# A change to a kernel

A Trainium2 kernel in raw Bass. Each change is traced through the code before it is run; then its result is given, and at the end why.

## The inputs

From the reference program:

~~~python
D_MODEL = 1024
BATCH = 1
SEQ = 256
DEPTH = 2
GRID_W = 64
CTX_LEN = 256
EPS = 1e-6
ROPE_THETA = 10000.0
Q_BLOCK = 128
FOURIER_WIDTH = D_MODEL // 4
FOURIER_GROUPS = 4
FOURIER_GROUP_DIM = FOURIER_WIDTH // FOURIER_GROUPS
DIFF_WIDTH = D_MODEL - FOURIER_WIDTH
DIFF_HEAD_DIM = 64
DIFF_V_DIM = 2 * DIFF_HEAD_DIM
DIFF_HEADS = DIFF_WIDTH // DIFF_V_DIM
IN_WIDTH_EVEN = 3 * DIFF_WIDTH + FOURIER_WIDTH
ATTN_SCALE = DIFF_HEAD_DIM ** -0.5
LAMBDA_STD = 0.1
CONV_WIDTH = 31
D_FF = -(-8 * D_MODEL // (3 * 256)) * 256
N_A_LAYERS = DEPTH // 2
N_B_LAYERS = DEPTH - N_A_LAYERS
D_RNN = D_MODEL
RG_HEADS = 4
RG_BLOCK = D_RNN // RG_HEADS
CONV_W = 4
RG_C = 8.0
HEAD_DIM = 128
N_HEADS = D_MODEL // HEAD_DIM
D_ATT = N_HEADS * HEAD_DIM
MOBA_BLOCK = 256
MOBA_TOPK = 3
Q_CHUNK = 16
NEG_INF = -1e30
_drawn_inputs = setup_inputs
def setup_inputs(seed=0):
    out = dict(first_inputs(seed))
    for name, value in second_inputs(seed + 1).items():
        if name != "x":
            out[name + "_2"] = value
    return out
def setup_inputs(seed=0):
    import zlib
    import numpy as np
    out = dict(_drawn_inputs(seed))
    spreads = {}
    factors = {'ev_lambda_q2': 8.0,
     'od_pw1_b': 8.0,
     'od_dw_b': 6.042,
     'od_ln_g': 3.55,
     'od_ln_b': 7.726,
     'od_pw2_b': 5.187,
     'norm_g_2': 5.685,
     'rg_conv_b_2': 7.574,
     'rg_b_a_2': 8.0,
     'rg_b_x_2': 8.0,
     'kv_norm_g_2': 8.0,
     'kv_mod_b_2': 8.0,
     'final_norm_g_2': 2.795}
    for name, (base, spread) in spreads.items():
        noise = np.random.default_rng([zlib.crc32(name.encode()), seed]).standard_normal(out[name].shape)
        drawn = base * np.exp(spread * noise) if base else spread * noise
        out[name] = jnp.asarray(drawn.astype(out[name].dtype))
    for name, factor in factors.items():
        out[name] = (out[name] * factor).astype(out[name].dtype)
    return out
~~~

## The kernel

This version passes the check below. Parts that the changes do not touch are left out, as marked.

~~~python
from contextlib import ExitStack
import concourse.bass as bass
from concourse import mybir
F32 = mybir.dt.float32
R32 = mybir.dt.float32r
BF16 = mybir.dt.bfloat16
ALU = mybir.AluOpType
ACT = mybir.ActivationFunctionType
AX_X = mybir.AxisListType.X
P = 128
D = 1024
KT = D // P
S = 256
NT = S // P
EPS = 1e-6
# ... lines 16 to 22 left out
RG_CONV = 4
RG_C = 8.0
A_HEADS = 8
UNIT = 2048
N_LAND = 6
N_SPLIT = 3
N_ALAND = 2
ADA0 = 8
def landing(u):
# ... lines 32 to 37 stand in the diff
JOBS = list(range(2, 20))
GATES = {0: "out", 3: "ffn0", 6: "pw2", 9: "ffn1", 12: "rg_out", 17: "att_out"}
ROW_ONLY = (0, 3, 9, 17)
SPREADS = ["out", "ffn0", "pw2", "pw2b", "ffn1", "rg_out", "att_out"]
BIASES_IN = {0: 1, 3: 4, 6: 4, 9: 5, 12: 7, 17: 7}
LOADS = ["out", "ffn0", "pw2b", "pw2", "ffn1", "rg_out", "att_out"]
# ... lines 44 to 51 left out
STAGES = [("in", 10), ("out", 4), ("ffn0", 3 * FCH), ("pw1", 8), ("pw2", 4), ("ffn1", 3 * FCH),
          ("rg_in", 8), ("rg_out", 4), ("kv", 8), ("att_in", 8), ("att_out", 4)]
BASE = {}
_n = 0
for _name, _count in STAGES:
    BASE[_name] = _n
# ... lines 58 to 72 left out
            places.append(order[u % N_SPLIT])
    return places
PLACE = _places()
# ... lines 76 to 83 stand in the diff
     ("ev_subln_g", 1)],
]
COL = {}
for _g, _rows in enumerate(ROW_GROUPS):
# ... lines 88 to 91 left out
FIRST_HALF = {"ss": NT, "ms": 1, "rstd": 1, "xn": NT}
SPLIT = {"full": KT, "hi": KT, "lo": KT}
TILED = {"ss": 2 * NT, "ms": NT, "rstd": NT, "xn": NT, "tr": NT * KT, "full": NT * 4, "act_full": NT * 4, "hi": NT * KT,
         "lo": NT * KT}
RESCALED = {"ss": 2 * NT, "ms": NT, "rstd": NT, "xn": NT}
PRODUCT = {"part": 2}
LN_DVE_HI = (2, 5, 8, 11, 14)
STEPS = [("n_x", {**FIRST_HALF, "tr": KT, "full": 4, "hi": 4, "lo": 4}),
         ("n_ctx", {**FIRST_HALF, "tr": KT, "act_full": 4, "hi": 4, "lo": 4}),
         ("n_x2", {"tr": KT, "full": 4, "hi": 4, "lo": 4}), ("n_ctx2", {"tr": KT, "act_full": 4, "hi": 4, "lo": 4}),
         ("sub", {"ss": 12, "ms": 2, "rstd": 2, "xn": 2 * NT, "tr": 2 * HEADS, "full": HEADS, "hi": HEADS, "lo": HEADS}),
         ("out", PRODUCT), ("n_ffn0", TILED), ("ffn0", {"part": 3}), ("n_pw1", TILED),
         ("ln", {"full": 2 * KT, "hi": 2 * KT - len(LN_DVE_HI), "lo": 2 * KT}), ("pw2", PRODUCT),
# ... lines 105 to 111 stand in the diff
for _stage, _adds in STEPS:
    for _kind, _count in _adds.items():
        STEPS_BEFORE[_kind, _stage] = _seen.get(_kind, 0)
# ... lines 115 to 126 left out
def at(base, i=None, step=0):
    return base if i is None else i * step + base
def build(nc, t_in, out):
    with ExitStack() as ctx:
        sems = {}
        def sem(name):
            if name not in sems:
                sems[name] = ctx.enter_context(nc.semaphore(name))
            return sems[name]
        def seen(kind, stage, n):
            return sem(kind), STEPS_BEFORE[kind, stage] + n
        ARENA = 16640
        def place(name, shape, offset, dtype=F32):
            return nc.alloc_sbuf_tensor_at(name, shape, dtype, offset=ARENA + offset)
        KB = 1024
        w_land = [place(f"w_land{i}", [P, UNIT], 8 * KB * i) for i in range(N_LAND)]
        BIG = 116 * KB
# ... lines 144 to 149 left out
        xT_hi = place("xT_hi", [P, KT, S], 164 * KB, R32)
        xT_lo = place("xT_lo", [P, KT, S], 172 * KB, R32)
        x = place("x", [P, NT, D], 180 * KB)
        S1 = 188 * KB
        xn = place("xn", [P, NT, D], S1)
# ... lines 155 to 167 left out
        pcol = small("pcol", [P, 3 * P])
        mcol = small("mcol", [P, 20 * KT])
        mcol_ctx = small("mcol_ctx", [P, 2 * KT])
# ... lines 171 to 179 left out
        a_col = small("a_col", [P, KT])
        b_col = small("b_col", [P, KT])
        ss = small("ss", [P, 12])
        ms = small("ms", [P, 12])
        rstd = small("rstd", [P, 12])
# ... lines 185 to 204 left out
        prow = place("prow", [P, 3, P], 112 * KB)
        ctx_x = place("ctx_x", [P, NT, D], BIG)
        ctx_full = place("ctx_full", [P, KT, S], BIG + 18 * KB)
# ... lines 208 to 213 stand in the diff
        ctxT_hi = place("ctxT_hi", [P, KT, S], BIG + 32 * KB, R32)
        ctxT_lo = place("ctxT_lo", [P, KT, S], BIG + 40 * KB, R32)
        qT = place("qT", [P, HEADS, S], BIG)
# ... lines 217 to 258 left out
        RUP = S + RG_CONV - 1
# ... lines 260 to 288 left out
        bank = [ctx.enter_context(nc.psum_tensor(f"bank{i}", [P, 512], F32)) for i in range(8)]
        COLS = bank[7]
        GATED = bank[6][:, :].rearrange("p (k s) -> p k s", k=2)
        JOB_ROWS = {1: bank[5], 2: bank[5], 9: bank[4]}
        landed = [sem(f"w_landed{i}") for i in range(N_LAND)]
        a_landed = [sem(f"a_landed{i}") for i in range(N_ALAND)]
        s_hi, s_lo, s_used = sem("w_hi"), sem("w_lo"), sem("w_used")
# ... lines 296 to 301 left out
        def kview(w, n=None):
            return w.rearrange("(k p) n -> p k n", p=P)
        def pc(name, k=0, n=1):
            return pcol[:, COL[name] + k:COL[name] + k + n]
# ... lines 306 to 309 left out
        def _(sp):
            def load_item(n, parts, i=None):
                if 6 <= n < 10:
                    sp.wait_ge(sem("ada0_used"), n - 5)
                elif 10 <= n < 12:
                    sp.wait_ge(s_lo, n - 9)
                elif 12 <= n < 16:
                    sp.wait_ge(sem("ada0_used"), n - 7)
                elif n >= 16:
                    sp.wait_ge(s_lo, at(n - N_LAND - ADA0 + 1, i, 6))
                slot = n % N_LAND
                for view, src in parts(w_land[slot]):
                    sp.dma_start(view, src).then_inc(landed[slot], 16)
            def load_unit(u, parts, i=None):
                load_item(landing(u), parts, i)
            def cols_half(w, col, j):
                def parts(land):
                    v = land[:, :].rearrange("p (k n) -> p k n", k=4)
                    return [(v[:, 2 * h:2 * h + 2, :],
                             kview(w)[:, 4 * j + 2 * h:4 * j + 2 * h + 2, bass.ds(col, 512)]) for h in range(2)]
                return parts
            def cols_pair(wa, ca, wb, cb, j):
                def parts(land):
                    v = land[:, :].rearrange("p (k n) -> p k n", k=4)
                    return [(v[:, :, 256 * h:256 * h + 256], kview(w)[:, 4 * j:4 * j + 4, bass.ds(c, 256)])
                            for h, (w, c) in enumerate(((wa, ca), (wb, cb)))]
                return parts
            def rows_pair(w, row, col=0):
                def parts(land):
                    v = land[:, :].rearrange("p (k n) -> p k n", k=2)
                    return [(v[:, h, :], w[bass.ds(row + h * P, P), col:col + D]) for h in range(2)]
# ... lines 341 to 346 stand in the diff
                    return [(v[:, :, g, :], kview(ada[0])[:, 2 * a:2 * a + 2, bass.ds(g * D + 512 * h, 512)]) for g in range(2)]
# ... lines 348 to 359 stand in the diff
                        load_item(6 + a, ada_half(a, 1))
                load_unit(u, in_cols[c](j))
            def load_dense(stage, w, n_cols):
# ... lines 363 to 365 left out
            def load_ffn(layer, loops):
# ... lines 367 to 371 left out
                for n in loops:
                    with sp.Fori(0, n) as i:
# ... lines 374 to 396 left out
            for n, (t, cols) in enumerate(pieces):
                sp.wait_ge(sem("result"), n + 1)
                sp.dma_start(out[0, t * P:(t + 1) * P, cols], xn[:, t, cols]).then_inc(sem("stored"), 16)
            sp.wait_ge(sem("stored"), 16 * len(pieces))
        @block.gpsimd
        def _(pool):
            pool.memset(silu_pad[:, :, :], 0.0).then_inc(sem("filled"), 1)
# ... lines 404 to 406 left out
            pool.memset(eps_col[:, :], EPS).then_inc(sem("filled"), 1)
            pool.wait_ge(sem("filled"), 3)
            def pow_half(stage, n):
                pool.wait_ge(*seen("ms", stage, 1))
                pool.tensor_tensor(rstd[:, 0:n], ms[:, 0:n], neg_half[:, 0:n], ALU.pow).then_inc(sem("rstd"), 1)
            def pow_heads(part, a, b):
                pool.wait_ge(*seen("ms", "sub", part))
                pool.tensor_tensor(rstd[:, a:b], ms[:, a:b], neg_half[:, a:b], ALU.pow).then_inc(sem("rstd"), 1)
            def pow_tiles(stage, ts=range(NT)):
                for t in ts:
                    pool.wait_ge(*seen("ms", stage, t + 1))
                    pool.tensor_tensor(rstd[:, t:t + 1], ms[:, t:t + 1], neg_half[:, t:t + 1], ALU.pow).then_inc(sem("rstd"), 1)
            def load_job(q, w, col, units=range(4), i=None):
                for j in units:
                    a = 4 * q + j
                    if a >= N_ALAND:
                        pool.wait_ge(s_step, at(2 * (a - N_ALAND) + 2, i, 8))
                    pool.dma_start(a_land[j % 2][:, :].rearrange("p (k n) -> p k n", k=2),
                                   kview(w)[:, 2 * j:2 * j + 2, bass.ds(col, D)]).then_inc(a_landed[j % 2], 16)
# ... lines 426 to 429 left out
            def gate_rows(q):
                pool.wait_ge(sem("row_bias_in"), 64 * BIASES_IN[q])
                if q in (6, 12):
                    pool.wait_ge(sem("rows_kept"), 3 if q == 6 else 8)
                    rows = kept_rows[:, 512:768]
                else:
                    pool.wait_ge(s_rows, rows_upto(q))
                    rows = job_rows[:, :]
                pool.tensor_tensor(rows, rows, row_bias[q][:, :], ALU.add).then_inc(sem("gate_rows"), 1)
                store_rows(GATES[q], rows)
            def store_rows(name, rows):
                pool.wait_ge(sem("gate_rows"), SPREADS.index(name) + 1)
                for g in range(4):
                    pool.dma_start(gate_dram[name][0:1, 256 * g:256 * g + 256], rows[32 * g:32 * g + 1, :]).then_inc(sem("gate_out"), 16)
            def load_gate(name, dst):
                pool.wait_ge(sem("gate_out"), gate_stored("pw2b" if name == "pw2" else name))
                pool.dma_start(dst[:, :], gate_dram[name][0:1, :].broadcast_to([P, D])).then_inc(sem("gate_in"), 16)
            ada_b, mod_b = t_in["ada_b"], t_in["mod_b_2"]
            ada = [t_in["ada_w"][n] for n in range(2)]
# ... lines 449 to 455 stand in the diff
                    pool.wait_ge(sem("rot"), 16)
                    pool.dma_start(dft[:, :, :], t_in["k_dft"].rearrange("(t p) n -> p t n", p=P)).then_inc(sem("dft_in"), 16)
                load_job(q, ada[0], (q + 2) * D, range(2, 4))
            pool.wait_ge(sem("turn"), 12)
            load_bias(0, ada_b[0:1, 2 * D:3 * D])
            gate_rows(0)
            load_job(3, ada[0], 5 * D, range(2))
# ... lines 463 to 468 left out
            load_job(3, ada[0], 5 * D, (2,))
# ... lines 470 to 473 left out
            def load_row(name, dst, landed_sem):
# ... lines 475 to 477 left out
                pool.dma_start(dst[:, :], src[0:1, :].broadcast_to([P, D])).then_inc(sem(landed_sem), 16)
# ... lines 479 to 501 left out
            pool.wait_ge(sem("gate_rows"), SPREADS.index("pw2") + 1)
# ... lines 503 to 530 left out
            pool.wait_ge(s_used, BASE["ffn1"] + 1)
# ... lines 532 to 542 left out
            pool.tensor_tensor(rstd[:, 4:4 + NT], ms[:, 4:4 + NT], neg_half[:, 0:NT], ALU.pow).then_inc(sem("rstd"), 1)
# ... lines 544 to 564 left out
        @block.scalar
        def _(act):
            def split_hi(u, i=None):
# ... lines 568 to 574 stand in the diff
            def job_copy(q, i=None, kept=None):
                act.wait_ge(s_sums, at(q + 1, i, 1))
                if q >= 4:
                    act.wait_ge(s_cols, at(cols_upto(q - 1), i, 1))
# ... lines 579 to 583 left out
                if i is not None:
                    act.activation(kept_rows[:, bass.ds(i * 256, 256)], COLS[:, 256:512], ACT.Copy).then_inc(sem("rows_kept"), 1)
                if kept is not None:
                    act.activation(kept_rows[:, kept * 256:kept * 256 + 256], COLS[:, 256:512], ACT.Copy).then_inc(sem("rows_kept"), 1)
                act.activation(rows_of(q)[:, :], src[:, 256:512], ACT.Copy).then_inc(s_rows, 1)
            def norm_square(stage, src, junk):
                for t in range(NT):
                    act.activation(junk[:, t, :], src[:, t, :], ACT.Square,
                                   accum_out=ss[:, t:t + 1]).then_inc(sem("ss"), 1)
            def half_squares(stage, residual_steps, ns=range(2 * NT), tiles_first=False):
                for n in ns:
                    t, c = (n // 2, n % 2) if tiles_first else (n % 2, n // 2)
                    act.wait_ge(sem("xres"), residual_steps + n + 1)
                    if n >= 2:
                        act.wait_ge(*seen("ss", stage, n - 1))
                    if n >= 2 and stage == "n_rg":
                        act.wait_ge(sem("ss_final"), n - 1)
                    act.activation(sq_half[:, n % 2, :], x[:, t, 512 * c:512 * c + 512], ACT.Square,
                                   accum_out=ss[:, 2 * t + c:2 * t + c + 1]).then_inc(sem("ss"), 1)
            def full_hi(stage, full, hi, ks=range(KT), first=0):
                for n, k in enumerate(ks):
                    act.wait_ge(*seen("full", stage, first + n + 1))
# ... lines 606 to 612 stand in the diff
                act.activation(w_hi[PLACE[u]][:, cols], w_land[n % N_LAND][:, cols],
                               ACT.Copy).then_inc((sem("w_hi_half"), s_hi)[h], 1)
            def split_halves(u):
                for h in range(2):
                    split_half(u, h)
            def tile_hi(stage, full, hi, shift, banks, unit, residual_steps=None):
                def upper(t, k):
                    cols = slice(t * P, t * P + P)
                    act.wait_ge(*seen("tr", stage, KT * t + 8))
                    act.activation(full[:, k, cols], bank[banks[t][1]][:, P * (k - 4):P * (k - 4) + P], ACT.Identity,
                                   scale=a_col[:, k:k + 1], bias=mc(shift, k, 1)).then_inc(sem("act_full"), 1)
                for t in range(NT):
                    cols = slice(t * P, t * P + P)
# ... lines 626 to 630 left out
                    for k in range(KT):
                        if (t, k) == (0, 6) and residual_steps is not None:
                            half_squares(stage, residual_steps, (3,))
                        act.wait_ge(*(seen("full", stage, 4 * t + k + 1) if k < 4 else seen("act_full", stage, 4 * t + k - 3)))
                        act.activation(hi[:, k, cols], full[:, k, cols], ACT.Copy).then_inc(sem("hi"), 1)
                        if k < 4:
                            upper(t, k + 4)
            def rows(name, src, n, g, r):
                act.dma_start(prow[r:r + n, g, :], src).then_inc(sem(f"prow{g}"), 16)
            def as_rows(name):
                h = t_in[name]
                if len(h.shape) == 1:
                    return h.rearrange("(r p) -> r p", p=P)
                if len(h.shape) == 3:
                    h = h[0]
                return h.rearrange("a (r p) -> (a r) p", p=P)
# ... lines 647 to 655 stand in the diff
                    r += n
            load_rows(0)
            act.wait_ge(sem("filled"), 5)
            act.activation(silu_c[:, 0, 0:1], eps_col[:, :], ACT.Silu).then_inc(sem("silu_c"), 1)
            load_rows(1)
            act.wait_ge(sem("cols_in"), 1)
            act.wait_ge(sem("silu_c"), 1)
            act.activation(silu_c[:, :, :], pcol[:, COL["c"]:COL["c"] + 24].rearrange("p (c k) -> p c k", c=3),
                           ACT.Silu).then_inc(sem("silu_c"), 1)
            act.wait_ge(sem("filled"), 1)
            act.activation(silu_pad[:, :, 0:2], pcol[:, COL["c"]:COL["c"] + 16].rearrange("p (c k) -> p k c", c=2),
                           ACT.Silu).then_inc(sem("silu_pad"), 1)
            act.wait_ge(sem("x_in"), 16)
# ... lines 669 to 679 stand in the diff
                    act.wait_ge(*seen("tr", stage, 4 * (n // 2) + 4))
                    act.activation(ctx_full[:, k, :], bank[4 + n // 2][:, 256 * (k % 2):256 * (k % 2) + 256], ACT.Identity,
                                   scale=b_col[:, k:k + 1], bias=mcol_ctx[:, k:k + 1]).then_inc(sem("act_full"), 1)
# ... lines 683 to 694 stand in the diff
                r = 64 * (g % 2)
                act.dma_start(four_w[r:r + 64, g // 2, r:r + 64], t_in["ev_fourier_w"][0, g]).then_inc(sem("consts_in"), 16)
            ctx_operand("n_ctx", range(4))
            for n, name in enumerate(("ev_lambda_q1", "ev_lambda_k1", "ev_lambda_q2", "ev_lambda_k2")):
# ... lines 699 to 705 stand in the diff
            def turn_copy(dst, h0, nh, tok):
                n = turned[0]
                turned[0] += 1
                act.wait_ge(sem("turn"), n + 1)
                act.activation(dst[:, h0:h0 + nh, tok:tok + P],
                               bank[4 + n % 2][:, 0:nh * P].rearrange("p (h s) -> p h s", h=nh),
                               ACT.Copy).then_inc(sem("turn_out"), 1)
# ... lines 713 to 724 left out
            act.activation(four_g[:, :, :, :].rearrange("p c f n -> p (c f n)"), bank[4][:, :], ACT.Copy).then_inc(sem("four_gs"), 1)
# ... lines 726 to 731 left out
            for t in range(NT):
                act.activation(k_ctx[:, t, :], bank[6 + t][:, :], ACT.Copy).then_inc(sem("in_act"), 1)
# ... lines 734 to 742 left out
            for t in range(NT):
                act.activation(k_ctx[:, t, 0:256], bank[2 + t][:, 0:256], ACT.Copy).then_inc(sem("in_act"), 1)
                act.activation(v_tok[:, t, 0:256], bank[2 + t][:, 256:512], ACT.Copy).then_inc(sem("in_act"), 1)
# ... lines 746 to 765 left out
                               accum_out=ss[:, n:n + 1]).then_inc(sem("ss"), 1)
# ... lines 767 to 809 left out
                               bias=eps_col[:, 0:1]).then_inc(sem("rstd"), 1)
# ... lines 811 to 827 left out
            def spectrum_out(c):
                act.wait_ge(sem("spec_mm"), c + 1)
                dst = spec[:, c, :] if c < 4 else few_spec[:, :]
# ... lines 831 to 933 left out
            def rg_turned(c, func=ACT.Copy):
                act.wait_ge(sem("rg_in_turn"), c + 1)
                for g in range(2):
                    k = 4 * (c % 2) + 2 * g
                    dst = ru_pad[:, k:k + 2, RG_CONV - 1:RUP] if c < 2 else gT[:, k:k + 2, :]
# ... lines 939 to 1089 left out
        def _(dve):
            count = [0]
            def link(ins):
                count[0] += 1
                ins.then_inc(sem("dve_chain"), 1)
                dve.wait_ge(sem("dve_chain"), count[0])
            def split_lo(u, i=None):
                if u >= UNITS:
                    return
                n = landing(u)
                dve.wait_ge(s_hi, at(u + 1, i, 6))
                dve.tensor_tensor(w_lo[PLACE[u]][:, :], w_land[n % N_LAND][:, :],
                                  w_hi[PLACE[u]][:, :].bitcast(F32), ALU.subtract).then_inc(s_lo, 1)
# ... lines 1103 to 1118 left out
            def job_cols(q, i=None):
                v = JOBS[q]
                dve.wait_ge(s_red, at(cols_upto(q), i, 1))
                if i is None:
                    dst, bias = mcol[:, v * KT:v * KT + KT], pcol[:, v * KT + (32 if v >= V_MOD0 else 0):][:, 0:KT]
                else:
                    dst = mcol[:, bass.ds(i * KT + v * KT, KT)]
                    bias = pcol[:, bass.ds(i * KT + (v * KT + (32 if v >= V_MOD0 else 0)), KT)]
                turned = turned_rows(q).rearrange("p (b g r) -> p g b r", b=2, g=4)[:, :, :, 0]
                dve.tensor_tensor(dst.rearrange("p (g b) -> p g b", g=4), turned, bias.rearrange("p (g b) -> p g b", g=4),
                                  ALU.add).then_inc(s_cols, 1)
            def norm_stats(stage, src, dst, n=NT, width=D):
                dve.wait_ge(*seen("ss", stage, n))
                dve.tensor_scalar(ms[:, 0:n], ss[:, 0:n], 1.0 / width, EPS, ALU.mult, ALU.add).then_inc(sem("ms"), 1)
                dve.wait_ge(*seen("rstd", stage, 1))
                if dst is not None:
                    for t in range(NT):
                        dve.tensor_scalar(dst[:, t, :], src[:, t, :], rstd[:, t:t + 1], None, ALU.mult).then_inc(sem("xn"), 1)
            def mod_cols(g, v_scale):
                link(dve.scalar_tensor_tensor(out=a_col[:, :], in0=mc(v_scale), scalar=1.0, in1=g, op0=ALU.add, op1=ALU.mult))
# ... lines 1139 to 1153 left out
                    ins.then_inc(sem("full"), 1)
# ... lines 1155 to 1181 left out
            def tile_mean(stage, t, squares):
# ... lines 1183 to 1193 left out
                                             op0=ALU.mult, op1=ALU.add).then_inc(sem("ms"), 1)
                elif stage == "n_last":
                    dve.tensor_tensor(mean_sq, ss[:, 2 * t:2 * t + 1], ss[:, 2 * t + 1:2 * t + 2], ALU.add).then_inc(sem("ms"), 1)
                else:
                    link(dve.tensor_tensor(mean_sq, ss[:, 2 * t:2 * t + 1], ss[:, 2 * t + 1:2 * t + 2], ALU.add))
                    dve.tensor_scalar(mean_sq, mean_sq, 1.0 / D, EPS, ALU.mult, ALU.add).then_inc(sem("ms"), 1)
            def last_reciprocal(t):
                dve.wait_ge(*seen("rstd", "n_last", t + 1))
                link(dve.reciprocal(rstd[:, t:t + 1], last_std[:, t:t + 1]))
            def tile_normed(stage, t):
                dve.wait_ge(*seen("rstd", stage, t + 1))
                dve.tensor_scalar(xn[:, t, :], x[:, t, :], rstd[:, t:t + 1], None, ALU.mult).then_inc(sem("xn"), 1)
            def split_lo_half(u, h, ready):
                n = landing(u)
                cols = slice(UNIT // 2 * h, UNIT // 2 * h + UNIT // 2)
                dve.wait_ge(*ready)
                return dve.tensor_tensor(w_lo[PLACE[u]][:, cols], w_land[n % N_LAND][:, cols],
                                         w_hi[PLACE[u]][:, cols].bitcast(F32), ALU.subtract)
            def half_ready(u):
                return sem("w_hi_half"), HALVED.index(u) + 1
            def tile_operand(stage, full, hi, lo, shift, banks, between, unit, squares=2 * NT):
# ... lines 1215 to 1220 left out
                for n in range(NT * KT):
# ... lines 1222 to 1233 left out
                    if k < 4:
                        if k == 0:
                            dve.wait_ge(*seen("tr", stage, n + 4))
                        dve.tensor_scalar(full[:, k, t * P:t * P + P], bank[banks[t][0]][:, P * k:P * k + P],
                                          a_col[:, k:k + 1], mc(shift, k, 1), ALU.mult, ALU.add).then_inc(sem("full"), 1)
                    if k >= 1:
                        low(n - 1)
                    if n == KT + 5:
                        split_lo_half(unit, 1, (s_hi, unit + 1)).then_inc(s_lo, 1)
                low(NT * KT - 1)
            def rows_turned(g, src):
                dve.wait_ge(sem("prow_tr"), g + 1)
                n = sum(k for _, k in ROW_GROUPS[g])
                dve.tensor_copy(pcol[:, g * P:g * P + n], src[:, 0:n]).then_inc(sem("cols_in"), 1)
            dve.wait_ge(sem("ident_in"), 16)
# ... lines 1249 to 1269 stand in the diff
                stage, n = x_stage(k)
                dve.wait_ge(*seen("tr", stage, 4 * (n // 2) + 4))
                dve.tensor_scalar(xfull[:, k, :], bank[4 + n // 2][:, 256 * (k % 2):256 * (k % 2) + 256], a_col[:, k:k + 1],
                                  mc(0, k, 1), ALU.mult, ALU.add).then_inc(sem("full"), 1)
# ... lines 1274 to 1276 left out
                dve.tensor_tensor(xT_lo[:, k, :], xfull[:, k, :], xT_hi[:, k, :].bitcast(F32), ALU.subtract).then_inc(sem("lo"), 1)
            def ctx_lows(stage, ks):
                for n, k in enumerate(ks):
# ... lines 1280 to 1302 stand in the diff
            scale_half(1)
            x_full(4)
            x_full(5)
            x_low(4)
            x_full(6)
            x_low(5)
            x_full(7)
            x_low(6)
            x_low(7)
            def lambda_dots():
# ... lines 1313 to 1316 left out
                dve.wait_ge(sem("cols_in"), 3)
# ... lines 1318 to 1408 left out
                dve.tensor_scalar(ms[:, a:b], ss[:, a:b], 1.0 / P, EPS, ALU.mult, ALU.add).then_inc(sem("ms"), 1)
# ... lines 1410 to 1414 left out
                    dve.tensor_tensor(o, o, r[:, t, :].unsqueeze(2).broadcast_to([P, h1 - h0, P]), ALU.mult).then_inc(sem("xn"), 1)
# ... lines 1416 to 1493 left out
            def ffn(layer, loops, first_job, left):
# ... lines 1495 to 1561 left out
                    link(dve.tensor_tensor(a_col[:, :], a_col[:, :], pc("final_g", 0, KT), ALU.mult))
# ... lines 1563 to 1577 left out
                    residual_late(*steps[2], lambda: tile_normed(after, 0))
                if layer == 0:
                    split_lo_half(ahead, 0, half_ready(ahead))
# ... lines 1581 to 1587 stand in the diff
            dve.wait_ge(sem("conv_in"), 208)
            def glu(c):
                dve.wait_ge(s_used, BASE["pw1"] + 2 * c + 2)
# ... lines 1591 to 1628 left out
            pw1 = BASE["pw1"]
# ... lines 1630 to 1759 left out
                    dve.tensor_tensor(y_full[:, k, :], uc[:, k, :], gT[:, k, :], ALU.mult).then_inc(sem("full"), 1)
# ... lines 1761 to 1859 left out
        def _(pe):
# ... lines 1861 to 1866 left out
            def half(u, j, hi, lo, banks, last=None, ready=None, ts=range(NT), ks=range(4), part=False):
                wh = w_hi[PLACE[u]][:, :].rearrange("p (k n) -> p k n", k=4)
                wl = w_lo[PLACE[u]][:, :].rearrange("p (k n) -> p k n", k=4)
                for t in ts:
                    for k in ks:
                        if ready is not None and ADDS[ready]["lo"] == NT * KT:
                            pe.wait_ge(*seen("lo", ready, KT * t + 4 * j + k + 1))
                        elif ready is not None and t == 0:
                            n = k + 1 if ready in ("n_x2", "n_ctx2") else 4 * j + k + 1
                            pe.wait_ge(*seen("lo", ready, min(n, ADDS[ready]["lo"])))
                        kt = 4 * j + k
                        ins = three(banks[t][:, :], hi[:, kt, t * P:t * P + P], lo[:, kt, t * P:t * P + P],
                                    wh[:, k, :], wl[:, k, :], kt == 0, kt == KT - 1)
                    if part and j == 1 and t == 0:
                        ins.then_inc(sem("part"), 1)
                if last is not None:
                    ins.then_inc(last, 1)
                return ins
            def turn_blocks(stage, src, k0):
                pe.wait_ge(*seen("xn", {"n_x2": "n_x", "n_ctx2": "n_ctx"}.get(stage, stage), NT))
                for k in (k0, k0 + 1):
                    for t in range(NT):
                        pe.transpose(bank[4 + k0 // 2 % 2][:, 256 * (k % 2) + t * P:256 * (k % 2) + t * P + P],
                                     src[:, t, k * P:k * P + P], ident[:, :]).then_inc(sem("tr"), 1)
# ... lines 1891 to 1914 left out
            def job_sums(q, i=None):
                pe.wait_ge(s_step, at(8 * q + 8, i, 8))
                if q >= 1:
                    pe.wait_ge(s_cols, at(cols_upto(q - 1), i, 1))
                    pe.wait_ge(s_rows, at(rows_upto(q - 1), i, 1))
                dst = JOB_ROWS.get(q, COLS)
# ... lines 1921 to 1940 left out
            def job_turn(q, i=None):
                pe.wait_ge(s_rows, at(rows_upto(q), i, 1))
# ... lines 1943 to 1945 left out
            pe.wait_ge(sem("ident_in"), 16)
            pe.wait_ge(sem("filled"), 3)
            def turn_rows(g, dst):
                pe.wait_ge(sem(f"prow{g}"), 16 * len(ROW_GROUPS[g]))
# ... lines 1950 to 1962 stand in the diff
                        r = 32 * (2 * e + g)
                        ins = pe.matmul(bank[a // 4 * 4][r:r + 32, :], silu_pad[:, 2 * (a % 4) + e, :], w[:, e, g, :],
# ... lines 1965 to 1980 stand in the diff
                pe.wait_ge(*seen("hi", "n_x", k + 1))
                for t in range(NT):
                    pe.matmul(bank[2 + t][:, :], xT_hi[:, k, t * P:t * P + P], wh0[:, k, :], start=k == 0, stop=False)
            pe.wait_ge(sem("w_lo_half"), 1)
            for k in range(2):
                for t in range(NT):
                    pe.matmul(bank[2 + t][:, :], xT_hi[:, k, t * P:t * P + P], wl0[:, k, :], start=False, stop=False)
            for k in range(2):
# ... lines 1989 to 2016 stand in the diff
                turn_blocks("n_ctx2", ctx_x, k)
            unit_wait(3)
            half(3, 1, xT_hi, xT_lo, bank[0:2], sem("in_lat"))
# ... lines 2020 to 2026 left out
            half(3, 1, ctxT_hi, ctxT_lo, bank[6:8], None, "n_ctx2", (0,))
# ... lines 2028 to 2046 left out
            turned = [0]
# ... lines 2048 to 2065 left out
            def turn_heads_out(heads):
                if heads[0] == 0:
                    pe.wait_ge(sem("d_exp"), 2 * len(ITS))
                pe.wait_ge(*seen("xn", "sub", NT if heads[0] == 0 else 2 * NT))
# ... lines 2070 to 2552 left out
            def turn_out(k, t):
                dst = turned_out(k // 2 if k < 4 else k - 2)[0]
# ... lines 2555 to 2598 left out
def constants():
# ... lines 2600 to 2623 left out
    def packed(first, second):
        rows = np.zeros((first.shape[0], 32))
# ... lines 2626 to 2650 left out
~~~

## The check

Each version is built for the chip and then run in the instruction-level simulator with its race detector on. The run must end, and the outputs must be finite and agree with the reference within bounds. A version can fail by a data race, a semaphore race, a deadlock, NaN or inf, wrong values, a read of memory that it has not written, or a refusal by the build. The simulator fills memory that was never written with NaN and refuses most reads of bytes that still belong to an earlier tile.

## Change 1, to the kernel above

~~~diff
--- before.py
+++ after.py
@@ -32,6 +32,8 @@
     return u + ADA0 // 2 if u < 2 else u + ADA0
 IN_UNITS = [(0, 0), (2, 0), (0, 1), (2, 1), (1, 0), (1, 1), (3, 0), (3, 1), (4, 0), (4, 1)]
 TAKEN = [0, 2, 1, 3]
+def landed_upto(n):
+    return 32 * (n // N_LAND + 1) - (16 if n % N_LAND in (4, 5) else 0)
 FCH = D_FF // 256
 NEG = -1e30
 V_MOD0, V_KV, V_MOD1 = 12, 15, 17
@@ -76,8 +78,8 @@
 def freed(u):
     return u - N_SPLIT if u - 1 in ASIDE or 1 <= u - TURNED <= N_SPLIT else u - N_SPLIT + 1
 ROW_GROUPS = [
-    [("ada_b", 96), ("c", 8), ("c_ctx", 8), ("c_2", 8), ("final_g", 8)],
-    [("mod_b_2_0", 24), ("kv_mod_b_2", 16), ("mod_b_2_1", 24), ("mix_norm_g", 16), ("ffn_norm_g", 16), ("norm_g_2", 16),
+    [("ada_b", 96), ("c", 8), ("c_ctx", 8), ("c_2", 8), ("mix_norm_g_0", 8)],
+    [("mod_b_2_0", 24), ("kv_mod_b_2", 16), ("mod_b_2_1", 24), ("mix_norm_g_1", 8), ("final_g", 8), ("ffn_norm_g", 16), ("norm_g_2", 16),
      ("kv_norm_g_2", 8), ("final_norm_g_2", 8)],
     [("od_dw_b", 8), ("od_ln_g", 8), ("od_ln_b", 8), ("od_pw2_b", 8),
      ("rg_conv_b_2", 8), ("rg_b_a_2", 8), ("rg_b_x_2", 8), ("rg_lambda_2", 8), ("rg_conv_w_2", 32),
@@ -105,7 +107,7 @@
          ("n_ffn1", TILED), ("ffn1", {"part": 3}),
          ("n_rg", TILED), ("n_final", {"rstd": 1}), ("rg", SPLIT), ("rg_out", PRODUCT), ("n_kv", TILED), ("n_att", {"tr": 2 * KT, **SPLIT}),
          ("ao", {"tr": 2 * KT, "hi": 6, "lo": 6}), ("att_out", PRODUCT), ("n_last", RESCALED)]
-HALVED = [0, BASE["out"] + 5, BASE["ffn0"] + 2, BASE["pw1"] + 1, BASE["pw1"] + 2, BASE["pw2"] + 5, BASE["ffn1"] + 2, BASE["rg_in"] + 2,
+HALVED = [0, 1, BASE["out"] + 5, BASE["ffn0"] + 2, BASE["pw1"] + 1, BASE["pw1"] + 2, BASE["pw2"] + 5, BASE["ffn1"] + 2, BASE["rg_in"] + 2,
           BASE["rg_out"] + 5, BASE["kv"] + 2, BASE["att_in"] + 6, BASE["att_in"] + 7, BASE["att_in"] + 8, BASE["att_in"] + 9]
 STEPS_BEFORE = {}
 _seen = {}
@@ -208,6 +210,7 @@
         ada_rows = place("ada_rows", [P, 2, 512], BIG + 8 * KB)
         silu_pad = place("silu_pad", [P, KT, 32], BIG + 12 * KB)
         ada_sel = place("ada_sel", [P, 4], BIG + 13 * KB)
+        quarter_sel = place("quarter_sel", [P, 2], BIG + 13 * KB + 32)
         ctx_junk = place("ctx_junk", [P, NT, D], BIG + 18 * KB)
         lam_in = place("lam_in", [P, 4, 64], BIG + 16 * KB)
         lam_junk = place("lam_junk", [P, 2, 64], BIG + 17 * KB)
@@ -341,6 +344,11 @@
                 return parts
             ada = t_in["ada_w"]
             w_in = t_in["ev_w_in"][0]
+            def ada_quarter(a, q):
+                def parts(land):
+                    v = land[:, :].rearrange("p (k g n) -> p k g n", k=4, g=2)
+                    return [(v[:, :, g, :], kview(ada[0])[:, 4 * a:4 * a + 4, bass.ds(g * D + 256 * q, 256)]) for g in range(2)]
+                return parts
             def ada_half(a, h):
                 def parts(land):
                     v = land[:, :].rearrange("p (k g n) -> p k g n", k=2, g=2)
@@ -348,12 +356,23 @@
                 return parts
             sp.dma_start(ident[:, :], t_in["k_ident"]).then_inc(sem("ident_in"), 16)
             sp.dma_start(x[:, :, :], t_in["x"][0].rearrange("(t p) d -> p t d", p=P)).then_inc(sem("x_in"), 16)
-            for a in range(4):
-                load_item(a, ada_half(a, 0))
+            load_item(0, ada_quarter(0, 0))
+            load_item(1, ada_quarter(1, 0))
             in_cols = [lambda j: cols_half(w_in, 0, j), lambda j: cols_pair(w_in, 512, w_in, 3 * DIFF_W, j),
                        lambda j: cols_half(w_in, 768, j), lambda j: cols_half(w_in, 1280, j),
                        lambda j: cols_half(w_in, 1792, j)]
+            firsts = [in_cols[c](j)(w_land[4 + u]) for u, (c, j) in enumerate(IN_UNITS[:2])]
+            sp.wait_ge(sem("x_in"), 16)
+            sp.dma_start(*firsts[0][0]).then_inc(sem("x_in"), 16)
+            sp.wait_ge(sem("ident_in"), 16)
+            sp.dma_start(*firsts[1][0]).then_inc(sem("ident_in"), 16)
+            load_item(2, ada_quarter(0, 1))
+            load_item(3, ada_quarter(1, 1))
+            for u in range(2):
+                sp.dma_start(*firsts[u][1]).then_inc(landed[4 + u], 16)
             for u, (c, j) in enumerate(IN_UNITS):
+                if u < 2:
+                    continue
                 if u == 2:
                     sp.dma_start(ctx_x[:, :, :], t_in["ctx"][0].rearrange("(t p) d -> p t d", p=P)).then_inc(sem("ctx_in"), 16)
                     for a in range(4):
@@ -449,7 +468,7 @@
             mod = [t_in["mod_w_2"][n] for n in range(2)]
             pow_half("n_x", NT)
             pow_half("n_ctx", NT)
-            pool.wait_ge(landed[landing(3) % N_LAND], 32 * (landing(3) // N_LAND + 1))
+            pool.wait_ge(landed[landing(3) % N_LAND], landed_upto(landing(3)))
             for q in range(3):
                 load_job(q, ada[0], (q + 2) * D, range(2))
                 if q == 2:
@@ -568,7 +587,7 @@
                 if u >= UNITS:
                     return
                 n = landing(u)
-                act.wait_ge(landed[n % N_LAND], at(32 * (n // N_LAND + 1), i, 32))
+                act.wait_ge(landed[n % N_LAND], at(landed_upto(n), i, 32))
                 if u >= N_SPLIT and u not in ASIDE:
                     act.wait_ge(s_used, at(freed(u), i, 6))
                 act.activation(w_hi[PLACE[u]][:, :], w_land[n % N_LAND][:, :], ACT.Copy).then_inc(s_hi, 1)
@@ -606,7 +625,10 @@
                     act.activation(hi[:, k, :], full[:, k, :], ACT.Copy).then_inc(sem("hi"), 1)
             def split_half(u, h):
                 n = landing(u)
-                act.wait_ge(landed[n % N_LAND], 32 * (n // N_LAND + 1))
+                if u < 2 and h == 0:
+                    act.wait_ge(sem(("x_in", "ident_in")[u]), 32)
+                else:
+                    act.wait_ge(landed[n % N_LAND], landed_upto(n))
                 if u >= N_SPLIT:
                     act.wait_ge(s_used, freed(u))
                 cols = slice(UNIT // 2 * h, UNIT // 2 * h + UNIT // 2)
@@ -647,9 +669,9 @@
             def load_rows(g):
                 r = 0
                 for name, n in ROW_GROUPS[g]:
-                    if name in ("mod_b_2_0", "mod_b_2_1"):
+                    if name in ("mod_b_2_0", "mod_b_2_1", "mix_norm_g_0", "mix_norm_g_1"):
                         layer = int(name[-1])
-                        src = as_rows("mod_b_2")[n * layer:n * layer + n, :]
+                        src = as_rows(name[:-2])[n * layer:n * layer + n, :]
                     else:
                         src = as_rows(name)
                     rows(name, src, n, g, r)
@@ -669,11 +691,11 @@
             norm_square("n_x", x, xn)
             load_rows(2)
             act.dma_start(rope[:, :, :, :], t_in["k_rope"].rearrange("(t p) c d -> p t c d", p=P)).then_inc(sem("consts_in"), 16)
-            act.wait_ge(sem("ada0_used"), ADA0 // 2)
+            act.wait_ge(sem("ada0_used"), 2)
             act.activation(ada_rows[:, 0, :], bank[0][:, :], ACT.Copy).then_inc(sem("ada0_rows"), 1)
             def x_hi(stage, ks):
-                for n, k in enumerate(ks):
-                    act.wait_ge(*seen("full", stage, n + 1))
+                for k in ks:
+                    act.wait_ge(*seen("full", stage, k % 4 + 1))
                     act.activation(xT_hi[:, k, :], xfull[:, k, :], ACT.Copy).then_inc(sem("hi"), 1)
             def ctx_operand(stage, ks):
                 for n, k in enumerate(ks):
@@ -683,12 +705,17 @@
                 for n, k in enumerate(ks):
                     act.wait_ge(*seen("act_full", stage, n + 1))
                     act.activation(ctxT_hi[:, k, :], ctx_full[:, k, :], ACT.Copy).then_inc(sem("hi"), 1)
-            split_halves(0)
-            x_hi("n_x", range(4))
-            split_hi(1)
+            split_half(0, 0)
+            x_hi("n_x", range(2))
+            split_half(1, 0)
+            act.wait_ge(sem("ada0_used"), 4)
+            act.activation(ada_rows[:, 1, :], bank[7][:, :], ACT.Copy).then_inc(sem("ada0_rows"), 1)
+            split_half(0, 1)
             act.wait_ge(sem("ctx_in"), 16)
             act.wait_ge(*seen("rstd", "n_x", 1))
             norm_square("n_ctx", ctx_x, ctx_junk)
+            x_hi("n_x", range(2, 4))
+            split_half(1, 1)
             act.dma_start(four_c[:, :, :], t_in["k_dft64"].rearrange("c p n -> p c n")).then_inc(sem("consts_in"), 16)
             act.wait_ge(sem("filled"), 4)
             for g in range(4):
@@ -699,7 +726,8 @@
                 act.dma_start(lam_in[:, n, :], t_in[name][0:1, :].broadcast_to([P, 64])).then_inc(sem("consts_in"), 16)
             split_hi(2)
             act.wait_ge(sem("ada0_used"), ADA0)
-            act.activation(ada_rows[:, 1, :], bank[4][:, :], ACT.Copy).then_inc(sem("ada0_rows"), 1)
+            act.wait_ge(sem("ada0_tr"), 8)
+            act.activation(ada_rows[:, 0, :], bank[4][:, :], ACT.Copy).then_inc(sem("ada0_rows"), 1)
             split_hi(3)
             x_hi("n_x2", range(4, KT))
             turned = [0]
@@ -1249,21 +1277,22 @@
             by_group = ident[:, :].rearrange("p (e h m) -> p e h m", e=2, h=2)
             dve.tensor_tensor(ada_sel[:, :].rearrange("p (h c) -> p h c", h=2), by_group[:, 0, :, 0:2], by_group[:, 1, :, 0:2],
                               ALU.add).then_inc(sem("ada_sel"), 1)
+            dve.wait_ge(sem("ada_sel"), 1)
+            dve.tensor_tensor(quarter_sel[:, :], ada_sel[:, 0:2], ada_sel[:, 2:4], ALU.add).then_inc(sem("ada_sel"), 1)
             rows_turned(0, bank[4])
             bias0 = pcol[:, 0:2 * KT].rearrange("p (v h b) -> p v h b", v=2, h=2)
             def ada0_half(h, src):
-                dve.wait_ge(sem("ada0_tr"), 4 * h + 4)
+                dve.wait_ge(sem("ada0_tr"), 12)
                 turned = src[:, 0:16].rearrange("p (b g c) -> p g b c", b=4, g=2)
                 for n, dst in enumerate((mcol[:, 0:2 * KT], mcol_ctx[:, :])):
                     dve.tensor_tensor(dst.rearrange("p (v h b) -> p v h b", v=2, h=2)[:, :, h, :], turned[:, :, :, n],
                                       bias0[:, :, h, :], ALU.add).then_inc(sem("ada0_cols"), 1)
             def scale_half(h):
                 ks = slice(4 * h, 4 * h + 4)
-                dve.wait_ge(sem("ada0_cols"), 2 * h + 2)
-                dve.wait_ge(sem("cols_in"), 2)
+                dve.wait_ge(sem("ada0_cols"), 4 + 2 * h)
                 for col, scales in ((a_col, mcol), (b_col, mcol_ctx)):
                     link(dve.scalar_tensor_tensor(out=col[:, ks], in0=scales[:, KT + 4 * h:KT + 4 * h + 4], scalar=1.0,
-                                                  in1=pc("mix_norm_g", 4 * h, 4), op0=ALU.add, op1=ALU.mult))
+                                                  in1=pc("mix_norm_g_0", 4 * h, 4), op0=ALU.add, op1=ALU.mult))
             def x_stage(k):
                 return ("n_x", k) if k < 4 else ("n_x2", k - 4)
             def x_full(k):
@@ -1280,23 +1309,42 @@
                     dve.wait_ge(*seen("hi", stage, n + 1))
                     dve.tensor_tensor(ctxT_lo[:, k, :], ctx_full[:, k, :], ctxT_hi[:, k, :].bitcast(F32),
                                       ALU.subtract).then_inc(sem("lo"), 1)
+            def quarter_cols(q, dst, n, src):
+                def by_kind(cols):
+                    return cols.rearrange("p (g k) -> p g k", g=2)[:, :, 2 * q:2 * q + 2]
+                turned = src.rearrange("p (g k c) -> p g k c", g=2, k=2)[:, :, :, n]
+                dve.tensor_tensor(by_kind(dst), turned, by_kind(pcol[:, 0:2 * KT]), ALU.add).then_inc(sem("ada0_cols"), 1)
+            def x_operand(q, src):
+                ks = slice(2 * q, 2 * q + 2)
+                dve.wait_ge(sem("ada0_tr"), 4 * q + 4)
+                quarter_cols(q, mcol[:, 0:2 * KT], 0, src)
+                dve.wait_ge(sem("ada0_cols"), 2 * q + 1)
+                link(dve.scalar_tensor_tensor(out=a_col[:, ks], in0=mcol[:, KT + 2 * q:KT + 2 * q + 2], scalar=1.0,
+                                              in1=pc("mix_norm_g_0", 2 * q, 2), op0=ALU.add, op1=ALU.mult))
+                x_full(2 * q)
+                x_full(2 * q + 1)
+                quarter_cols(q, mcol_ctx[:, :], 1, src)
             norm_stats("n_x", x, xn)
-            rows_turned(1, bank[6])
-            ada0_half(0, bank[1])
-            scale_half(0)
-            x_full(0)
-            x_full(1)
+            x_operand(0, bank[1][:, 0:8])
             split_lo_half(0, 0, half_ready(0)).then_inc(sem("w_lo_half"), 1)
             x_low(0)
             x_low(1)
-            x_full(2)
-            x_full(3)
+            split_lo_half(1, 0, half_ready(1)).then_inc(sem("w_lo_half"), 1)
             split_lo_half(0, 1, (s_hi, 1)).then_inc(s_lo, 1)
+            x_operand(1, bank[6][:, 256:264])
             x_low(2)
             x_low(3)
-            split_lo(1)
-            norm_stats("n_ctx", ctx_x, ctx_x)
-            rows_turned(2, bank[6])
+            dve.wait_ge(*seen("ss", "n_ctx", NT))
+            dve.tensor_scalar(ms[:, 0:NT], ss[:, 0:NT], 1.0 / D, EPS, ALU.mult, ALU.add).then_inc(sem("ms"), 1)
+            split_lo_half(1, 1, (s_hi, 2)).then_inc(s_lo, 1)
+            dve.wait_ge(*seen("rstd", "n_ctx", 1))
+            for t in range(NT):
+                dve.tensor_scalar(ctx_x[:, t, :], ctx_x[:, t, :], rstd[:, t:t + 1], None, ALU.mult).then_inc(sem("xn"), 1)
+            dve.wait_ge(sem("ada0_cols"), 4)
+            link(dve.scalar_tensor_tensor(out=b_col[:, 0:4], in0=mcol_ctx[:, KT:KT + 4], scalar=1.0, in1=pc("mix_norm_g_0", 0, 4),
+                                          op0=ALU.add, op1=ALU.mult))
+            rows_turned(1, bank[6][:, 0:P])
+            rows_turned(2, bank[6][:, P:2 * P])
             ctx_lows("n_ctx", range(4))
             split_lo(2)
             ada0_half(1, bank[5])
@@ -1581,7 +1629,7 @@
                     split_lo_half(ahead, 1, (s_hi, ahead + 1)).then_inc(s_lo, 1)
                 return [steps[3]]
             left = ffn(0, 5, 4, left)
-            mod_cols(pc("mix_norm_g", KT, KT), 7)
+            mod_cols(pc("mix_norm_g_1", 0, KT), 7)
             tile_operand("n_pw1", xfull, xT_hi, xT_lo, 6, AFTER_FFN, left, BASE["pw1"] + 2)
             series_terms((3, 1))
             series_ended()
@@ -1950,13 +1998,21 @@
                 n = sum(k for _, k in ROW_GROUPS[g])
                 pe.transpose(dst[:, 0:n], prow[0:n, g, :], ident[0:n, 0:n]).then_inc(sem("prow_tr"), 1)
             turn_rows(0, bank[4])
-            def ada0_sums(v, dst):
+            def ada0_sums(rows, dst, sel):
+                n = sel.shape[1]
                 for b in range(4):
-                    pe.matmul(dst[:, 4 * b:4 * b + 4], ada_rows[:, v, b * P:b * P + P], ada_sel[:, :],
+                    pe.matmul(dst[:, n * b:n * b + n], ada_rows[:, rows, b * P:b * P + P], sel[:, :],
                               start=True, stop=True).then_inc(sem("ada0_tr"), 1)
+            def quarter_products(q, a, dst):
+                n = 2 * q + a
+                pe.wait_ge(landed[n], 32)
+                w = w_land[n][:, :].rearrange("p (k n) -> p k n", k=4)
+                for k in range(4):
+                    ins = pe.matmul(dst[32 * k:32 * k + 32, :], silu_pad[:, 4 * a + k, :], w[:, k, :], start=a == 0, stop=a == 1)
+                ins.then_inc(sem("ada0_used"), 1)
             def ada0_products(a):
                 n = a if a < 4 else a + 2
-                pe.wait_ge(landed[n % N_LAND], 32 * (n // N_LAND + 1))
+                pe.wait_ge(landed[n % N_LAND], landed_upto(n))
                 w = w_land[n % N_LAND][:, :].rearrange("p (k g n) -> p k g n", k=2, g=2)
                 for e in range(2):
                     for g in range(2):
@@ -1965,16 +2021,13 @@
                                         start=a % 4 == 0, stop=a % 4 == 3)
                 ins.then_inc(sem("ada0_used"), 1)
             pe.wait_ge(sem("silu_pad"), 1)
-            ada0_products(0)
-            ada0_products(1)
-            turn_rows(1, bank[6])
-            ada0_products(2)
-            for k in (0, 2):
-                turn_blocks("n_x", xn, k)
-            ada0_products(3)
-            pe.wait_ge(sem("ada_sel"), 1)
+            for a in range(2):
+                quarter_products(0, a, bank[0])
+            turn_blocks("n_x", xn, 0)
+            pe.wait_ge(sem("ada_sel"), 2)
             pe.wait_ge(sem("ada0_rows"), 1)
-            ada0_sums(0, bank[1])
+            ada0_sums(0, bank[1], quarter_sel)
+            turn_blocks("n_x", xn, 2)
             wh0, wl0 = (w[0][:, :].rearrange("p (k n) -> p k n", k=4) for w in (w_hi, w_lo))
             pe.wait_ge(sem("w_hi_half"), 1)
             for k in range(2):
@@ -1989,28 +2042,37 @@
                 pe.wait_ge(*seen("lo", "n_x", k + 1))
                 for t in range(NT):
                     pe.matmul(bank[2 + t][:, :], xT_lo[:, k, t * P:t * P + P], wh0[:, k, :], start=False, stop=False)
+            for a in range(2):
+                quarter_products(1, a, bank[7])
+            pe.wait_ge(sem("w_lo_half"), 2)
+            half(1, 0, xT_hi, xT_lo, bank[0:2], None, None, (0,), (0, 1))
+            pe.wait_ge(sem("ada0_rows"), 2)
+            ada0_sums(1, bank[6][:, 256:264], quarter_sel)
+            pe.wait_ge(sem("ada0_cols"), 2)
+            half(1, 0, xT_hi, xT_lo, bank[0:2], None, None, (1,), (0, 1))
+            turn_rows(1, bank[6][:, 0:P])
+            turn_rows(2, bank[6][:, P:2 * P])
             unit_wait(0)
             half(0, 0, xT_hi, xT_lo, bank[2:4], s_used, "n_x", range(NT), (2, 3))
-            pe.wait_ge(sem("ada0_cols"), 2)
             unit_wait(1)
-            half(1, 0, xT_hi, xT_lo, bank[0:2], None, None, (0,))
-            turn_rows(2, bank[6])
+            half(1, 0, xT_hi, xT_lo, bank[0:2], None, None, (0,), (2, 3))
             pe.wait_ge(*seen("full", "n_x", 4))
             for k in (0, 2):
                 turn_blocks("n_ctx", ctx_x, k)
-            half(1, 0, xT_hi, xT_lo, bank[0:2], None, None, (1,))
-            pe.wait_ge(sem("cols_in"), 3)
-            half(1, 0, ctxT_hi, ctxT_lo, bank[6:8], None, "n_ctx", (0,))
+            half(1, 0, xT_hi, xT_lo, bank[0:2], None, None, (1,), (2, 3))
             pe.wait_ge(*seen("act_full", "n_ctx", 4))
             for a in range(4, ADA0):
                 ada0_products(a)
+            pe.wait_ge(sem("cols_in"), 3)
+            pe.wait_ge(sem("ada0_cols"), 4)
+            half(1, 0, ctxT_hi, ctxT_lo, bank[6:8], None, "n_ctx", (0,))
+            pe.wait_ge(sem("ada0_rows"), 3)
+            ada0_sums(0, bank[5], ada_sel)
+            turn_blocks("n_x2", xn, 4)
             half(1, 0, ctxT_hi, ctxT_lo, bank[6:8], None, None, (1,), (0, 1))
-            pe.wait_ge(sem("ada0_rows"), 2)
-            ada0_sums(1, bank[5])
-            turn_blocks("n_x2", xn, 4)
+            pe.wait_ge(sem("ada0_cols"), 6)
+            turn_blocks("n_x2", xn, 6)
             half(1, 0, ctxT_hi, ctxT_lo, bank[6:8], s_used, None, (1,), (2, 3))
-            pe.wait_ge(sem("ada0_cols"), 4)
-            turn_blocks("n_x2", xn, 6)
             unit_wait(2)
             half(2, 1, xT_hi, xT_lo, bank[2:4], s_used, "n_x2")
             for k in (4, 6):
~~~

### Trace

1. The hunks in order.
- `landed_upto(n)`: 16 less for slots 4 and 5.
- `ROW_GROUPS`: `mix_norm_g` split into `_0` (group 0) and `_1` (group 1), `final_g` moved to group 1.
- `HALVED`: gains unit 1.
- `quarter_sel`: [P,2] at BIG+13 KB+32.
- SP: items 0-3 become quarters; the first halves of units 0 and 1 count on `x_in` and `ident_in`, the second halves on `landed[4]` and `landed[5]`.
- Pool and `split_hi`: use `landed_upto`.
- `split_half`: waits 32 on `x_in` or `ident_in` for units 0 and 1, h=0.
- `load_rows`: strips the new suffixes.
- ACT: bank 0, then bank 7, then bank 4 into `ada_rows`; halves of units 0 and 1 interleaved with `x_hi` and the ctx squares.
- DVE: `quarter_sel`, `x_operand`, and `b_col` written after the ctx `xn` products.
- `mod_cols`: renamed constant.
- PE: quarter products into banks 0 and 7, sums into bank 1, bank 6[256:264] and bank 5, row transposes into bank 6[0:256].

2. Landing counts. Items 4 and 5 give 16, and each receives one increment of 16 on `landed`. Item 10 gives 64-16=48: 16 plus two DMAs of 16. Items 0-3 have two DMAs each, so 32. The loop step of 32 is unchanged. The counts agree.

3. Could the reused `x_in` be met by the wrong DMA? SP runs `sp.wait_ge(sem("x_in"), 16)` before issuing the second DMA, so 16 can only mean the first and 32 means both. `ident_in` is the same. This matches the Trainium skill's DMA page on sharing a semaphore between transfers in flight.

4. Slot reuse. Items 6-9 wait for `ada0_used` 1-4, and `quarter_products` takes n=2q+a = 0,1,2,3 in that order. Items 10 and 11 wait for `s_lo` 1 and 2, raised by `split_lo_half(0,1)` and `split_lo_half(1,1)`. Both first halves stand earlier on the strict-FIFO DVE queue. Items 12-15 wait for 5-8. The order is kept.

5. Quarter arithmetic. For k=0..3 the output is rows 32k..32k+31, 512 columns, start at a=0 and stop at a=1. Each k owns its quadrant, so the four starts clear separate bits. `ada_sel` column 2h+c has ones in rows 32h+c and 64+32h+c; adding its halves gives ones in all four quadrants. The sum writes 2 columns for each b, 8 in all, and the view `(g k c)` with k=2 reads b=2g+k. Columns 0:256 are shift and 256:512 scale, matching `by_kind`. The DVE waits for `ada_sel` 1 before the second add, and PE waits for 2. Values are right, and `quarter_sel` (8 bytes) lies past the 16 bytes of `ada_sel`.

6. Do the waits form a cycle? ACT copies bank 0 at `ada0_used` 2, and PE reaches 2 needing only landings and `silu_pad`. PE sums give `ada0_tr` 4, DVE does `x_operand(0)`, ACT does `x_hi` 0 and 1, DVE gives the lows, and PE continues to `quarter_products(1,·)`. `ada0_used` 4 then frees ACT for bank 7. PE's `w_lo_half` 2 needs `w_hi_half` 2, which ACT issued before waiting for `ada0_used` 4. `ada0_tr` 8 frees `x_operand(1)`. `ada0_cols` climbs 1,2 / 3,4 / 5,6, and the waits are 2, 4 and 6. No cycle appears.

7. Banks 0 and 1. Bank 0 is rewritten by `half(1,0,...,(0,),(0,1))` after `ada0_rows` 1, which PE waited for. Bank 1 is rewritten after `ada0_cols` 2, the second DVE read of `bank[1][:, 0:8]`. Closed by those two waits.

8. Bank 6. Is `turn_rows(1, bank[6][:, 0:P])` ordered after the DVE reads of `bank[6][:, 256:264]`? Those reads raise `ada0_cols` to 3 and 4. After `ada0_sums(1, ...)` PE waits only for `ada0_cols` 2, met by `x_operand(0)`, then `prow1`. The second read also follows two `x_full` calls, so PE can write bank 6 during it. Columns differ, yet the Trainium skill's PSUM page states that TensorE writing and VectorE reading one bank and quadrant collide even at disjoint columns. Likewise `turn_rows(2, ...)` has no wait for `rows_turned(1, ...)`, which is free at `prow_tr` 2. This is an unordered bank conflict.

9. `b_col`. The old `scale_half(0)` wrote both `a_col` and `b_col` before `x_full(0)`, and PE's `pe.wait_ge(*seen("full", "n_x", 4))` carried that order to the ctx transposes. Now `x_operand` writes only `a_col`. DVE issues the two ctx multiplications with `.then_inc(sem("xn"), 1)`, then waits for `ada0_cols` 4, and only then writes `b_col[:, 0:4]`. What does the reader wait for? `ctx_operand("n_ctx", range(4))` waits for `tr` 4 and reads `scale=b_col[:, k:k + 1]`. PE's `turn_blocks("n_ctx", ctx_x, 0)` waits for `xn` at NT, then transposes. Earlier PE waits (`full` 4, `s_lo` 2, `lo`) are all raised by DVE before `b_col`. ACT's own earlier waits (`ctx_in`, `rstd`, `full`, `filled` 4) precede it too. The `link` increment goes to `dve_chain`, which the printed ACT and PE lines between do not wait for. So the write and the read of `b_col` have no order at all, in SBUF, with the same bytes.

10. `mcol_ctx` in the same read: its first-half columns are written by `quarter_cols` before `xn`, so DVE's `ada0_cols` 4 wait before `b_col` is not what protects it. The second writer completes earlier on the DVE queue, with later semaphore-carrying instructions behind it. The fault is `b_col` alone.

11. Remaining places. `ada_rows[:, 0, :]` is rewritten after `ada0_tr` 8, past the four sums reading it. Bank 4 is overwritten by `turn_blocks("n_x2", xn, 4)` after `ada0_rows` 3, and bank 5 by k=6 after `ada0_cols` 6. Ctx products into banks 6 and 7 follow `cols_in` 3, `ada0_cols` 4 and the earlier `ada0_rows` 2. `final_g` and `mix_norm_g_1` land in group 1, still 128 rows (24+16+24+8+8+16+16+8+8). These hold.

12. Weighing. The bank 6 overlap comes first in program order, and its being reported depends on bank-level checking. The missing order on `b_col` is plain same-byte sharing on every schedule; depending on timing it could also read unwritten bytes, but the absence of an order is certain. The expected first failure is a data race.

Verdict before the run: it fails with a data race (chance of passing: 7 in 100).

### Result

The version failed with a data race.

~~~text
PsumBankConflict: PSUM bank conflict (core 0): DVE READ(bank6) and the earlier PE WRITE(bank6) both use PSUM bank 6, partitions 0-31, and nothing orders them: the earlier instruction is PE instruction #59 and engine DVE is only synchronized with PE instructions through #51.
Prior Instruction I-4639 :  PE Matmult wait:S[prow2]>=160 out=[dt.float32@bank6_set+128:[[512, 128], [1, 97]]] in=[dt.float32@ident_76_set:[[128, 97], [1, 97]], dt.float32@prow_117_set+256:[[384, 97], [1, 128]]] start_tensor_calc=True stop_tensor_calc=True is_transpose=True tile_size=(128, 128) tile_position=(0, 0)  update:S[prow_tr]++1
Current Instruction I-2523 : DVE TensorTensor wait:S[ada0_tr]>=8 out=[dt.float32@mcol_79_set+2:[[160, 128], [8, 2], [1, 2]]] in=[dt.float32@bank6_set+256:[[512, 128], [2, 4]], dt.float32@pcol_78_set+2:[[384, 128], [8, 2], [1, 2]]] op=AluOpType.add  update:S[ada0_cols]++1
~~~

## Trying a fix

Step 8: PE #59 is `turn_rows(2, ...)`; DVE's `ada0_tr` 8 read is synchronized only through #51. PE must wait for `ada0_cols` 4, and `rows_turned(1, ...)` for both transposes, `prow_tr` 3. Step 9's separate `b_col` fault needs its write before the ctx `xn` products.

~~~diff
--- before.py
+++ after.py
@@ -1338,10 +1338,11 @@
             dve.tensor_scalar(ms[:, 0:NT], ss[:, 0:NT], 1.0 / D, EPS, ALU.mult, ALU.add).then_inc(sem("ms"), 1)
             split_lo_half(1, 1, (s_hi, 2)).then_inc(s_lo, 1)
+            dve.wait_ge(sem("ada0_cols"), 4)
+            link(dve.scalar_tensor_tensor(out=b_col[:, 0:4], in0=mcol_ctx[:, KT:KT + 4], scalar=1.0, in1=pc("mix_norm_g_0", 0, 4),
+                                          op0=ALU.add, op1=ALU.mult))
             dve.wait_ge(*seen("rstd", "n_ctx", 1))
             for t in range(NT):
                 dve.tensor_scalar(ctx_x[:, t, :], ctx_x[:, t, :], rstd[:, t:t + 1], None, ALU.mult).then_inc(sem("xn"), 1)
-            dve.wait_ge(sem("ada0_cols"), 4)
-            link(dve.scalar_tensor_tensor(out=b_col[:, 0:4], in0=mcol_ctx[:, KT:KT + 4], scalar=1.0, in1=pc("mix_norm_g_0", 0, 4),
-                                          op0=ALU.add, op1=ALU.mult))
+            dve.wait_ge(sem("prow_tr"), 3)
             rows_turned(1, bank[6][:, 0:P])
             rows_turned(2, bank[6][:, P:2 * P])
@@ -2051,4 +2052,5 @@
             pe.wait_ge(sem("ada0_cols"), 2)
             half(1, 0, xT_hi, xT_lo, bank[0:2], None, None, (1,), (0, 1))
+            pe.wait_ge(sem("ada0_cols"), 4)
             turn_rows(1, bank[6][:, 0:P])
             turn_rows(2, bank[6][:, P:2 * P])
~~~

`ada0_cols` 4 follows both DVE reads of the sums, and `prow_tr` 3 follows both row transposes, so bank 6 alternates in order. `b_col` completes before the `xn` increments that lead through PE to ACT. The waits add cycle risk, but DVE reaches `ada0_cols` 4 from PE work already issued, and both row transposes precede any need for `cols_in`. Counts and space stay unchanged. A hidden fault in left-out lines remains the main risk. Chance of passing: 80 in 100.

The patched version passed the check.

The run confirms that no check stops the patched version in the simulator; it was not run on a chip. Both bank 6 waits are real order, so the patch cures the fault. Both row transposes now start only after the two DVE adds of `x_operand(1, ...)` that read bank 6, and `rows_turned(1, ...)` now waits for group 2 too. The moved `b_col` was not tested alone. The forecast's "any need for `cols_in`" is false: ACT's wait for `cols_in` 1, on which PE's wait for `silu_pad` rests, comes earlier and is met by `rows_turned(0, ...)`.

## Why change 1 failed

The rule that decides the case is in the Trainium skill's PSUM page: a TensorE write and a VectorE read keep apart by bank and quadrant, so disjoint columns are no defence.

Before the change the sums lay in banks 1 and 5. `turn_rows(2, bank[6])` followed `pe.wait_ge(sem("ada0_cols"), 2)`, which DVE raised only after `rows_turned(1, bank[6])`.

The fault is real on a chip if the two overlap: that page reports error 1004 and wrong data for the reader.

The trace in hindsight. The forecast was right, though step 12 leaned mainly on `b_col`. Step 8 holds the reported fault. It named `turn_rows(1, ...)` against the reads of the sums; the message names the transpose after it, under the same missing wait.

Step 6 is false in "the waits are 2, 4 and 6": `x_operand` also waits for `2 * q + 1`, so 1 and 3. No cycle results.

Step 12's doubt about bank-level checking is settled: it is checked. Step 9's `b_col` fault was not shown by a run, since the check stopped at bank 6; the printed lines support it, and the patched version does not have it. Step 8's second pair, `turn_rows(2, ...)` against `rows_turned(1, ...)`, was not reported by a run either, and is closed there by `prow_tr` 3.

To carry over. When small results are packed into one PSUM bank at different columns, check that something orders each access against every access by another of TensorE, VectorE and ScalarE to the same bank and 32-partition quadrant, reads and writes alike: a write after the earlier reads, and a read before any later write is free to start. When a helper that wrote two operands is split, check that the second is still written before the increment its reader depends on.
